# A change to a kernel

A Trainium2 kernel in Tile. Each change is traced through the code before it is run; then its result is given, and at the end why.

## The inputs

From the reference program:

~~~python
D_MODEL = 1024
BATCH = 1
SEQ = 512
DEPTH = 1
N_MEM = 256
GM_GROUPS = 4
GM_DIM = 128
GM_CHUNK = 128
GM_WIDTH = GM_GROUPS * GM_DIM
DN_HEADS = 4
DN_DK = 128
DN_DV = 128
DN_CHUNK = 64
CONV_W = 4
DN_QK = DN_HEADS * DN_DK
DN_V = DN_HEADS * DN_DV
MIX_WIDTH = GM_WIDTH + DN_V
D_FF = 4 * D_MODEL
XA_HEADS = 4
XA_DIM = D_MODEL // XA_HEADS
EPS = 1e-6
IN_SIZES = (GM_WIDTH, GM_WIDTH, DN_QK, DN_QK, DN_V, DN_V, DN_HEADS, DN_HEADS)
D_IN = 2 * GM_WIDTH + 2 * DN_QK + 2 * DN_V + 2 * DN_HEADS
PLE_DIM = 256
ML_HEADS = 4
ML_DQK = 128
ML_DV = 256
ML_CONV = 4
ML_CHUNK = 64
SW_Q_HEADS = 16
SW_KV_HEADS = 4
SW_HEAD_DIM = 64
SW_WINDOW = 128
D_FF_2 = 4 * D_MODEL
ML_QK_W = ML_HEADS * ML_DQK
ML_V_W = ML_HEADS * ML_DV
SW_Q_W = SW_Q_HEADS * SW_HEAD_DIM
SW_KV_W = SW_KV_HEADS * SW_HEAD_DIM
SPLIT_SIZES = (2 * ML_QK_W, ML_V_W, ML_V_W, 2 * ML_HEADS, SW_Q_W, SW_KV_W, SW_KV_W, D_MODEL, D_MODEL)
N_IN = sum(SPLIT_SIZES)
_drawn_inputs = setup_inputs
def setup_inputs(seed=0):
    out = dict(first_inputs(seed))
    for name, value in second_inputs(seed + 1).items():
        if name != "x":
            out[name + "_2"] = value
    return out
def setup_inputs(seed=0):
    import zlib
    import numpy as np
    out = dict(_drawn_inputs(seed))
    spreads = {}
    factors = {'norm_mix': 2.988,
     'gm_ln_g': 8.0,
     'gm_ln_b': 8.0,
     'gm_bs': 6.104,
     'dn_onorm': 6.638,
     'norm_xa': 8.0,
     'norm_mem': 8.0,
     'norm_ffn': 10.263,
     'mlstm_norm_g_2': 4.117,
     'sinks_2': 8.0,
     'norm_ple_g_2': 27.26}
    for name, (base, spread) in spreads.items():
        noise = np.random.default_rng([zlib.crc32(name.encode()), seed]).standard_normal(out[name].shape)
        drawn = base * np.exp(spread * noise) if base else spread * noise
        out[name] = __import__('jax').numpy.asarray(drawn.astype(out[name].dtype))
    for name, factor in factors.items():
        out[name] = (out[name] * factor).astype(out[name].dtype)
    return out
~~~

## The kernel

This version passes the check below. Parts that the changes do not touch are left out, as marked.

~~~python
import math
from contextlib import ExitStack
import numpy as np
import concourse.bass as bass
import concourse.tile as tile
from concourse import mybir
F32 = mybir.dt.float32
F32R = mybir.dt.float32r
I32 = mybir.dt.int32
AF = mybir.ActivationFunctionType
ALU = mybir.AluOpType
AX = mybir.AxisListType
PSUM = bass.MemoryType.PSUM
P = 128
KT = 8
T = 512
NB = 4
EPS = 1e-6
NEG = -1.0e30
GC = math.sqrt(2.0 / math.pi)
VEC8 = ["norm_mix", "norm_xa", "norm_mem", "norm_ffn", "norm_final", "norm_mix_g_2",
        "mlstm_norm_g_2", "norm_mlp_g_2", "norm_ple_g_2", "final_norm_g_2"]
VCOL = {n: 8 * i for i, n in enumerate(VEC8)}
C_CONV1 = 8 * len(VEC8)
C_CONV2 = C_CONV1 + 48
C_ONORM = C_CONV2 + 32
NVEC = C_ONORM + 1
ROWS = [("dn_a_log", 4), ("dn_dt_bias", 4), ("b_if_2", 8), ("sinks_2", 16)]
RCOL = {}
# ... lines 30 to 33 left out
NROW = _c
MASKS = ["ident", "upper", "slower", "bd16", "bd32", "m16", "m32", "prev", "cur"]
BMASKS = ["ident16", "half"]
# ... lines 37 to 50 left out
class Kern:
    def __init__(self, tc, ctx, D, out, dbg=None):
        self.tc, self.nc, self.ctx, self.D, self.out = tc, tc.nc, ctx, D, out
        self.dbg = dbg or {}
        self.const = ctx.enter_context(tc.tile_pool(name="const", bufs=1))
        self.wp = ctx.enter_context(tc.tile_pool(name="wp", bufs=3))
        self.sp = ctx.enter_context(tc.tile_pool(name="sp", bufs=1))
        self.tp = ctx.enter_context(tc.tile_pool(name="tp", bufs=2))
        self.pd = ctx.enter_context(tc.tile_pool(name="pd", bufs=3, space=PSUM))
        self.ps = ctx.enter_context(tc.tile_pool(name="ps", bufs=1, space=PSUM))
        self.n = 0
    def uid(self, s):
        self.n += 1
        return f"{s}_{self.n}"
    def dump(self, name, ap):
        if name in self.dbg:
            self.nc.sync.dma_start(self.dbg[name], ap)
    def slot(self, i, shape, dt=F32):
        return (self.sp if i < 9 else self.sp2).tile(shape, dt, tag=f"S{i}", name=self.uid(f"S{i}"))
    def t(self, pool, shape, tag, dt=F32, bufs=None):
        return pool.tile(shape, dt, tag=tag, name=self.uid(tag), bufs=bufs)
    def psd(self):
        return self.pd.tile([P, T], F32, tag="d", name=self.uid("psd"))
    def psc(self, tag, bufs=None):
        return self.pc.tile([P, T], F32, tag=tag, name=self.uid(tag), bufs=bufs)
    def psums(self):
        return self.tc.tile_pool(name=self.uid("pc"), bufs=2, space=PSUM)
    def pss(self):
        return self.ps.tile([P, T], F32, tag="s", name=self.uid("pss"))
    def pair(self, sl, dt=F32R):
        a, b = (self.slot(i, [P, 4, T], dt) for i in sl)
        return [a[:, k] for k in range(4)] + [b[:, k] for k in range(4)]
    def mask(self, n):
        return self.masks[:, MASKS.index(n), :]
    def maskb(self, n, b=4):
        i = MASKS.index(n)
        return self.masks[:, i:i + 1, :].broadcast_to([P, b, P])
    def bmask(self, n):
        i = BMASKS.index(n)
        return self.bmasks[:, i:i + 1, :]
    def vcol(self, name, k):
        c = VCOL[name] + k
        return self.vec[:, c:c + 1]
    def row(self, name, w):
        return self.rows[:, RCOL[name]:RCOL[name] + w]
    def setup(self):
        nc, D = self.nc, self.D
        self.x = self.const.tile([P, KT, T], F32, name="x_fm")
        self.vec = self.const.tile([P, NVEC], F32, name="vec")
        nc.scalar.dma_start(self.vec, D["vec"])
        self.w0 = self.wgran("w_in_u", 0)
        for k in range(KT):
            nc.scalar.dma_start(self.x[:, k], D["x"][:, k])
        self.rows = self.const.tile([P, NROW], F32, name="rows")
        nm = len(MASKS) * P
        mt = self.const.tile([P, nm + 32 * len(BMASKS)], F32, name="masks")
# ... lines 107 to 110 left out
        self.ones = self.const.tile([P, P], F32, name="ones")
        nc.vector.memset(self.ones, 1.0)
        for c in (VCOL["mlstm_norm_g_2"],):
            nc.vector.tensor_scalar(out=self.vec[:, c:c + 8], in0=self.vec[:, c:c + 8], scalar1=0.5, scalar2=None, op0=ALU.mult)
        c0, c1 = C_CONV1, C_CONV2 + 32
        nc.vector.tensor_scalar(out=self.vec[:, c0:c1], in0=self.vec[:, c0:c1], scalar1=0.5, scalar2=None, op0=ALU.mult)
    def rsqrt(self, pool, v, n, tag):
        nc = self.nc
        i = self.t(pool, [P, n], tag + "i", I32)
        y = self.t(pool, [P, n], tag + "y")
        t = self.t(pool, [P, n], tag + "t")
        nc.vector.tensor_scalar(out=i, in0=v.bitcast(I32), scalar1=1, scalar2=None, op0=ALU.logical_shift_right)
        nc.vector.tensor_scalar(out=y.bitcast(I32), in0=i, scalar1=-1, scalar2=0x5f3759df, op0=ALU.mult, op1=ALU.add)
        for _ in range(3):
            nc.vector.tensor_tensor(out=t, in0=y, in1=y, op=ALU.mult)
            nc.vector.scalar_tensor_tensor(out=t, in0=t, scalar=-0.5, in1=v, op0=ALU.mult, op1=ALU.mult)
            nc.vector.scalar_tensor_tensor(out=y, in0=t, scalar=1.5, in1=y, op0=ALU.add, op1=ALU.mult)
        return y
    def softplus(self, pool, z, n, tag):
        nc = self.nc
        m = lambda s: self.t(pool, [P, n], tag + s)
        e, s, w, a = m("e"), m("s"), m("w"), m("a")
        nc.vector.tensor_scalar(out=s, in0=z, scalar1=-1.0, scalar2=None, op0=ALU.mult)
# ... lines 134 to 146 left out
    def wload(self, src, kt, n):
        nc = self.nc
        raw = self.t(self.wp, [P, kt, n], "wr", bufs=2)
        nc.sync.dma_start(raw, src)
        hi = self.t(self.wp, [P, kt, n], "wh", F32R)
        lo = self.t(self.wp, [P, kt, n], "wl", F32R)
        nc.scalar.copy(hi, raw)
        nc.vector.tensor_tensor(out=lo, in0=raw, in1=hi.bitcast(F32), op=ALU.subtract)
        return hi, lo
    def wgran(self, name, g, n=256, nk=8):
        src = self.D[name]
        parts = [self.wload(src[g, h], 4, n) for h in range(nk // 4)]
        hi = [parts[k // 4][0][:, k % 4] for k in range(nk)]
        lo = [parts[k // 4][1][:, k % 4] for k in range(nk)]
        return hi, lo
    def mm3(self, ps, ah, al, bh, bl, first, last):
        mm = self.nc.tensor.matmul
        mm(ps, ah, bh, start=first, stop=False)
        mm(ps, ah, bl, start=False, stop=False)
        mm(ps, al, bh, start=False, stop=last)
    def proj_fm(self, w, xh, xl, tiles, evac, ncol=T, pool=None):
        wh, wl = w
        nk = len(xh)
        for j, o in enumerate(tiles):
            ps = self.psd()
            c = slice(j * P, (j + 1) * P)
            for k in range(nk):
                self.mm3(ps[:, :ncol], wh[k][:, c], wl[k][:, c], xh[k], xl[k], k == 0, k == nk - 1)
            evac(o, ps[:, :ncol])
    def proj_fm2(self, w, xh, xl, tiles, evac):
        wh, wl = w
        pss = [self.psd() for _ in tiles]
        nk = len(xh)
        for k in range(nk):
            for j, ps in enumerate(pss):
                c = slice(j * P, (j + 1) * P)
                self.mm3(ps, wh[k][:, c], wl[k][:, c], xh[k], xl[k], k == 0, k == nk - 1)
        for o, ps in zip(tiles, pss):
            evac(o, ps)
    def proj_tm(self, w, xh, xl, n, evac, ntt=NB):
        wh, wl = w
        nk = len(xh)
        for tt in range(ntt):
            ps = self.psd()
            c = slice(tt * P, (tt + 1) * P)
            for k in range(nk):
                self.mm3(ps[:, :n], xh[k][:, c], xl[k][:, c], wh[k][:, :n], wl[k][:, :n], k == 0, k == nk - 1)
            evac(tt, ps[:, :n])
    def split_sb(self, hi, lo, src, scale=None):
        nc = self.nc
        if scale is None:
            nc.scalar.copy(hi, src)
            nc.vector.tensor_tensor(out=lo, in0=src, in1=hi.bitcast(F32), op=ALU.subtract)
        else:
            nc.scalar.activation(hi, src, AF.Copy, scale=scale)
            nc.vector.scalar_tensor_tensor(out=lo, in0=src, scalar=scale, in1=hi.bitcast(F32), op0=ALU.mult, op1=ALU.subtract)
    def sq_acc(self, acc, src, k, scale=None, n=T):
        nc = self.nc
        kw = {} if scale is None else {"scale": scale}
        if k == 0:
            nc.scalar.activation(acc, src, AF.Square, **kw)
        else:
            sq = self.t(self.tp, [P, n], "sq")
            nc.scalar.activation(sq, src, AF.Square, **kw)
            nc.gpsimd.tensor_tensor(out=acc, in0=acc, in1=sq, op=ALU.add)
    def tok_rs(self, acc, tag, ntt=NB, eps=EPS, mul=None):
        nc = self.nc
        ps = self.pss()
        for b in range(ntt):
            nc.tensor.matmul(ps[:, b:b + 1], acc[:, b * P:(b + 1) * P], self.ones[:, 0:1], start=True, stop=True)
        v = self.t(self.tp, [P, ntt], tag + "v")
        nc.vector.tensor_scalar(out=v, in0=ps[:, :ntt], scalar1=1.0 / 1024, scalar2=eps, op0=ALU.mult, op1=ALU.add)
        return self.rsqrt(self.tp, v, ntt, tag)
    def tok_bc(self, rs, tag, ntt=NB, pool=None):
        nc = self.nc
        rb = self.t(self.tp, [P, ntt, P], "e1")
        nc.vector.tensor_copy(rb, rs.rearrange("p (b o) -> p b o", o=1).broadcast_to([P, ntt, P]))
        ps = self.pss()
        for b in range(ntt):
            nc.tensor.transpose(ps[:, b * P:(b + 1) * P], rb[:, b], self.mask("ident"))
        bc = self.t(self.tp, [P, ntt * P], "bc", bufs=1)
        nc.scalar.copy(bc, ps[:, :ntt * P])
        return bc
    def norm_tile(self, k, xh, xl, acc, gname):
        self.split_sb(xh[k], xl[k], self.x[:, k], self.vcol(gname, k))
        self.sq_acc(acc, self.x[:, k], k)
    def new_acc(self):
        return self.t(self.tp, [P, T], "acc", bufs=1)
    def conv_silu(self, ps, rs_bc, col, out):
        nc = self.nc
        xr = self.t(self.tp, [P, T], "e1")
        nc.vector.tensor_tensor(out=xr, in0=ps, in1=rs_bc, op=ALU.mult)
        c = self.t(self.tp, [P, T], "e2")
        w = lambda j: self.vec[:, col + j:col + j + 1]
        nc.scalar.activation(c, xr, AF.Copy, scale=w(3))
        for j in (2, 1, 0):
            s = 3 - j
            nc.vector.scalar_tensor_tensor(out=c[:, s:], in0=xr[:, :T - s], scalar=w(j), in1=c[:, s:], op0=ALU.mult, op1=ALU.add)
        th = self.t(self.tp, [P, T], "sq")
        nc.scalar.activation(th, c, AF.Tanh)
        nc.vector.scalar_tensor_tensor(out=out, in0=th, scalar=1.0, in1=c, op0=ALU.add, op1=ALU.mult)
    def gelu2(self, x, out, n):
        nc = self.nc
        a = self.t(self.tp, [P, n], "e2")
        nc.scalar.activation(a, x, AF.Square)
        nc.vector.tensor_scalar(out=a, in0=a, scalar1=0.044715, scalar2=1.0, op0=ALU.mult, op1=ALU.add)
        nc.vector.tensor_tensor(out=a, in0=a, in1=x, op=ALU.mult)
        nc.scalar.activation(a, a, AF.Tanh, scale=GC)
        nc.vector.scalar_tensor_tensor(out=out, in0=a, scalar=1.0, in1=x, op0=ALU.add, op1=ALU.mult)
    def mixer(self):
        nc, tc, D = self.nc, self.tc, self.D
        xh, xl = self.pair((0, 1)), self.pair((2, 3))
        acc = self.new_acc()
        for k in range(KT):
            self.norm_tile(k, xh, xl, acc, "norm_mix")
        rs = self.tok_rs(acc, "rs")
        bc = self.tok_bc(rs, "bc")
        with tc.tile_pool(name="mx", bufs=2) as mp, self.psums() as self.pc:
            self.mp = mp
            self.gm(xh, xl, rs, bc)
            self.deltanet(xh, xl, rs, bc)
    def gm(self, xh, xl, rs, bc):
        nc, mp = self.nc, self.mp
        gu = self.slot(4, [P, 4, T])
        gw = self.slot(8, [P, 4, T])
        wsT = gw[:, 3].rearrange("p (g t) -> p g t", g=4)
        nc.scalar.dma_start(wsT, self.D["gm_ws"])
        nc.gpsimd.tensor_tensor(out=wsT, in0=wsT, in1=self.maskb("upper"), op=ALU.mult)
        gr = gw[:, 0:3]
        nc.scalar.dma_start(gr, self.D["gm_rows"].broadcast_to([P, 3, T]))
        vs = self.slot(7, [P, NB, 4, P])
        vl = [vs[:, c] for c in range(NB)]
        def ev_u(o, ps):
            xr = self.t(self.tp, [P, T], "e1")
            nc.vector.tensor_tensor(out=xr, in0=ps, in1=bc, op=ALU.mult)
            self.gelu2(xr, gu[:, o], T)
        def ev_v(g2):
            def f(tt, ps):
                xr = self.t(self.tp, [P, 256], "e1")
                nc.scalar.activation(xr, ps, AF.Copy, scale=rs[:, tt:tt + 1])
                v = self.t(self.tp, [P, 2, P], "sq")
                self.gelu2(xr, v.rearrange("p a b -> p (a b)"), 256)
                st = self.t(mp, [P, 2, 6], "gs", bufs=1)
                ag = self.t(mp, [P, 2, 2], "gt")
                for i in range(2):
                    nc.vector.bn_stats(out=st[:, i], in_=v[:, i])
                    nc.vector.bn_aggr(out=ag[:, i], in_=st[:, i])
                ve = self.t(mp, [P, 2], "ge")
                nc.vector.tensor_scalar(out=ve, in0=ag[:, :, 1], scalar1=4.0 * EPS, scalar2=None, op0=ALU.add)
                r = self.rsqrt(mp, ve, 2, "gr")
                dst = vl[tt][:, 2 * g2:2 * g2 + 2]
                for i in range(2):
                    nc.vector.tensor_scalar(out=dst[:, i], in0=v[:, i], scalar1=ag[:, i, 0:1], scalar2=r[:, i:i + 1], op0=ALU.subtract, op1=ALU.mult)
                c = slice(g2 * 256, g2 * 256 + 256)
                d2 = vl[tt].rearrange("p a b -> p (a b)")[:, c]
                nc.gpsimd.tensor_tensor(out=d2, in0=d2, in1=gr[:, 0, c], op=ALU.mult)
                nc.gpsimd.tensor_tensor(out=d2, in0=d2, in1=gr[:, 1, c], op=ALU.add)
            return f
        self.proj_fm2(self.w0, xh, xl, (0, 1), ev_u)
        self.proj_fm(self.wgran("w_in_u", 1), xh, xl, (2, 3), ev_u)
        for g in range(2):
            self.proj_tm(self.wgran("w_in_gv", g), xh, xl, 256, ev_v(g))
        ya_h, ya_l = self.slot(5, [P, 4, T], F32R), self.slot(6, [P, 4, T], F32R)
        for c in range(NB):
            ps = self.pss()
            for g in range(4):
                nc.tensor.matmul(ps[:, g * P:(g + 1) * P], vl[c][:, g], wsT[:, g], start=True, stop=True)
            m = self.t(self.tp, [P, 4, P], "e1")
            cs = slice(c * P, (c + 1) * P)
            nc.vector.tensor_tensor(out=m, in0=ps.rearrange("p (g t) -> p g t", g=4), in1=gr[:, 2].rearrange("p (g t) -> p g t", g=4), op=ALU.add)
            nc.vector.scalar_tensor_tensor(out=m, in0=m, scalar=0.5, in1=gu[:, :, cs], op0=ALU.mult, op1=ALU.mult)
            self.split_sb(ya_h[:, :, cs], ya_l[:, :, cs], m)
        self.ya = ([ya_h[:, k] for k in range(4)], [ya_l[:, k] for k in range(4)])
    def add_res(self, o, ps):
        self.nc.vector.tensor_tensor(out=self.x[:, o], in0=ps, in1=self.x[:, o], op=ALU.add)
    def deltanet(self, xh, xl, rs, bc):
        nc, mp = self.nc, self.mp
        ba = self.t(mp, [P, NB, 8], "ba", bufs=1)
        def ev_gate(c0, n):
            def f(tt, ps):
                r = rs[:, tt:tt + 1]
                if c0 + n > T:
                    nc.vector.tensor_scalar(out=ba[:, tt], in0=ps[:, T - c0:n], scalar1=r, scalar2=None, op0=ALU.mult)
                m = min(n, T - c0)
                g = self.t(self.tp, [P, 260], "e1")[:, :m]
                th = self.t(self.tp, [P, 260], "sq")[:, :m]
                nc.vector.tensor_scalar(out=g, in0=ps[:, :m], scalar1=r, scalar2=0.5, op0=ALU.mult, op1=ALU.mult)
                nc.scalar.activation(th, g, AF.Tanh)
                nc.vector.scalar_tensor_tensor(out=gate[:, tt, c0:c0 + m], in0=th, scalar=1.0, in1=g, op0=ALU.add, op1=ALU.mult)
            return f
        for h in range(4):
            q, k = self.t(mp, [P, T], "dq"), self.t(mp, [P, T], "dk")
            def ev_qk(o, ps, h=h, q=q, k=k):
                self.conv_silu(ps, bc, C_CONV1 + 4 * (4 * o + h), (q, k)[o])
            self.proj_fm(self.wgran("w_in_qk", h), xh, xl, (0, 1), ev_qk)
            if h % 2 == 0:
                v2 = [self.t(mp, [P, T], "dv") for _ in range(2)]
                def ev_v(o, ps, h=h, v2=v2):
                    self.conv_silu(ps, bc, C_CONV1 + 4 * (8 + h + o), v2[o])
                self.proj_fm(self.wgran("w_in_v", h // 2), xh, xl, (0, 1), ev_v)
            if h == 0:
                gate = self.slot(7, [P, NB, T])
                self.proj_tm(self.wgran("w_in_gate", 1, 260), xh, xl, 260, ev_gate(260, 260))
                pr = self.dn_prep(ba)
                self.proj_tm(self.wgran("w_in_gate", 0, 260), xh, xl, 260, ev_gate(0, 260))
                yb_h, yb_l = self.slot(4, [P, 4, T], F32R), self.slot(8, [P, 4, T], F32R)
            self.dn_head(h, q, k, v2[h % 2], pr, gate, yb_h, yb_l)
        for g in range(4):
            self.proj_fm(self.wgran("w_out_a", g, nk=4), *self.ya, (2 * g, 2 * g + 1), self.add_res)
        self.yb = ([yb_h[:, k] for k in range(4)], [yb_l[:, k] for k in range(4)])
    def dn_prep(self, ba):
        nc, mp = self.nc, self.mp
        m = lambda tag: self.t(mp, [P, NB, 4], tag, bufs=1)
        beta, z = m("beta"), m("dz")
        nc.scalar.activation(beta, ba[:, :, 0:4], AF.Tanh, scale=0.5)
        nc.vector.tensor_scalar(out=beta, in0=beta, scalar1=1.0, scalar2=0.5, op0=ALU.add, op1=ALU.mult)
        bias = lambda n: self.row(n, 4).rearrange("p (o h) -> p o h", o=1).broadcast_to([P, NB, 4])
        nc.vector.tensor_tensor(out=z, in0=ba[:, :, 4:8], in1=bias("dn_dt_bias"), op=ALU.add)
        sp = self.softplus(mp, z.rearrange("p b h -> p (b h)"), 16, "sf")
        ea = self.t(mp, [P, 4], "ea", bufs=1)
        nc.scalar.activation(ea, self.row("dn_a_log", 4), AF.Exp)
        g = m("dg")
        nc.vector.scalar_tensor_tensor(out=g, in0=sp.rearrange("p (b h) -> p b h", h=4), scalar=-1.0,
                                       in1=ea.rearrange("p (o h) -> p o h", o=1).broadcast_to([P, NB, 4]), op0=ALU.mult, op1=ALU.mult)
        g2 = g.rearrange("p b h -> p (b h)")
        ps = self.psc("c0")
        nc.tensor.matmul(ps[:, 0:16], self.mask("upper"), g2, start=True, stop=True)
        nc.tensor.matmul(ps[:, 16:32], self.ones, g2, start=True, stop=True)
        dd = self.t(mp, [P, 2, 16], "dd", bufs=1)
        nc.vector.tensor_copy(dd, ps[:, 0:32])
        ee = self.t(mp, [P, 3, NB, 4], "ee", bufs=1)
        e3 = ee.rearrange("p a b h -> p a (b h)")
        nc.scalar.activation(e3[:, 0:2], dd, AF.Exp)
        nc.vector.tensor_tensor(out=dd[:, 0], in0=dd[:, 1], in1=dd[:, 0], op=ALU.subtract)
        nc.scalar.activation(e3[:, 2], dd[:, 0], AF.Exp)
        return dict(beta=beta, g=g, edec=ee[:, 0], edl=ee[:, 1], wl=ee[:, 2])
    def dn_head(self, h, q, k, v, pr, gate, yb_h, yb_l):
        nc, mp = self.nc, self.mp
        V, TT = nc.vector, nc.vector.tensor_tensor
        blk = lambda ap, b: ap[:, b * P:(b + 1) * P]
        col = lambda ap: ap.rearrange("p (b o) -> p b o", o=1).broadcast_to([P, NB, P])
        b4 = lambda tag, bufs=2: self.t(mp, [P, NB, P], tag, bufs=bufs)
        v4 = lambda ps: ps.rearrange("p (b t) -> p b t", b=NB)
        ident = self.mask("ident")
        e = str(h % 2)
        psc = lambda: self.psc("c" + e)
        def transp(src):
            ps = psc()
            for b in range(NB):
                nc.tensor.transpose(blk(ps, b), blk(src, b), ident)
            return ps
        def mm4(lhs, rhs):
            ps = psc()
            for b in range(NB):
                nc.tensor.matmul(blk(ps, b), lhs(b), rhs(b), start=True, stop=True)
            return ps
        ss = self.t(mp, [P, 2, NB], "dss")
        psq = transp(q)
        for b in range(NB):
            nc.scalar.activation(blk(psq, b), blk(psq, b), AF.Square, accum_out=ss[:, 0, b:b + 1])
        psk = transp(k)
        for b in range(NB):
            nc.scalar.activation(blk(psq, b), blk(psk, b), AF.Square, accum_out=ss[:, 1, b:b + 1])
        s2 = ss.rearrange("p a b -> p (a b)")
        V.tensor_scalar(out=s2, in0=s2, scalar1=EPS, scalar2=None, op0=ALU.add)
        r = self.rsqrt(mp, s2, 8, "dr")
        s1 = self.t(mp, [P, NB], "ds1", bufs=1)
        TT(out=s1, in0=r[:, 4:8], in1=r[:, 4:8], op=ALU.mult)
        TT(out=s1, in0=s1, in1=pr["beta"][:, :, h], op=ALU.mult)
        kd = self.t(mp, [P, NB], "dkd", bufs=1)
        TT(out=kd, in0=s1, in1=pr["wl"][:, :, h], op=ALU.mult)
        ri = self.t(mp, [P, NB], "dvi", bufs=1)
        TT(out=ri, in0=ss[:, 1], in1=r[:, 4:8], op=ALU.mult)
        ed = pr["edec"][:, :, h:h + 1]
        slg = b4("slg", 1)
        nc.gpsimd.tensor_tensor(out=slg, in0=self.maskb("slower"), in1=pr["g"][:, :, h:h + 1].broadcast_to([P, NB, P]), op=ALU.mult)
        psD = mm4(lambda b: slg[:, b], lambda b: self.mask("upper"))
        E = slg
        nc.scalar.activation(E, v4(psD), AF.Exp)
        nc.gpsimd.tensor_tensor(out=E, in0=E, in1=self.maskb("upper"), op=ALU.mult)
        TT(out=E, in0=E, in1=col(s1), op=ALU.mult)
        kdec, ked, vt = b4("kdec"), b4("ked"), b4("vt")
        TT(out=ked, in0=v4(psk), in1=ed.broadcast_to([P, NB, P]), op=ALU.mult)
        TT(out=kdec, in0=v4(psk), in1=col(kd), op=ALU.mult)
        psG = mm4(lambda b: blk(k, b), lambda b: blk(k, b))
        M = b4("dM")
        TT(out=M, in0=v4(psG), in1=E, op=ALU.mult)
        psQ = mm4(lambda b: blk(k, b), lambda b: blk(q, b))
        QKT = b4("QKT")
        TT(out=QKT, in0=v4(psQ), in1=E, op=ALU.mult)
        psv = transp(v)
        TT(out=vt, in0=v4(psv), in1=col(ri), op=ALU.mult)
        b32 = lambda tag: self.t(mp, [P, NB, 32], tag + e, bufs=1)
        vn_ = lambda ps, n: ps[:, :NB * n].rearrange("p (b c) -> p b c", b=NB)
        flat = lambda ap: ap.rearrange("p b c -> p (b c)")
        split = lambda ap, c: ap.rearrange("p b (o c) -> p b o c", c=c)
        def mmp(lhs, rhs, n):
            ps = psc()
            for b in range(NB):
                nc.tensor.matmul(ps[:, b * n:(b + 1) * n], lhs[:, b], rhs(b), start=True, stop=True)
            return vn_(ps, n)
        def masked(out, n):
            nc.gpsimd.tensor_tensor(out=out, in0=M, in1=self.maskb(n), op=ALU.mult)
            return out
        Md = masked(b4("dT"), "bd16")
        psL = mmp(Md, lambda b: self.bmask("ident16")[:, 0, :16], 16)
        Lp, Rp = b32("dVb")[:, :, :16], b32("dY")[:, :, :16]
        nc.scalar.copy(Lp, psL)
        Vt, Mo = b4("dV"), b4("dA" + e, 1)
        bl = lambda t, o: t[0:32].rearrange("p b c -> p (b c)")[:, o:o + 256].rearrange("p (r c) -> p r c", r=16)
        Lb, Tb, Ob = bl(Vt, 0), bl(Vt, 256), bl(Mo, 0)
        nc.gpsimd.memset(Tb, 0.0)
        nc.gpsimd.memset(flat(Tb)[:, 0::17], 1.0)
        for b in range(NB):
            nc.sync.dma_start(Lb[8 * b:8 * b + 8], Lp[:, b])
        for j in range(15):
            n, m = 15 - j, j + 1
            nc.vector.tensor_tensor(out=Ob[:, :n, :m], in0=Lb[:, m:, j:m].broadcast_to([32, n, m]),
               in1=Tb[:, j:m, :m].broadcast_to([32, n, m]), op=ALU.mult)
            nc.vector.tensor_tensor(out=Tb[:, m:, :m], in0=Tb[:, m:, :m], in1=Ob[:, :n, :m], op=ALU.subtract)
        for b in range(NB):
            nc.sync.dma_start(Rp[:, b], Tb[8 * b:8 * b + 8])
        T_ = b32("dTb")
        TT(out=split(T_, 16), in0=split(Rp, 16).broadcast_to([P, NB, 2, 16]),
           in1=split(self.bmask("half"), 16).broadcast_to([P, NB, 2, 16]), op=ALU.mult)
        Md = masked(Md, "m16")
        masked(Mo, "m32")
        for lv, Mx in ((16, Md), (32, Mo)):
            psY = mmp(Mx, lambda b: T_[:, b], 32)
            Vb = b32("dVb")
            V.transpose(flat(Vb), flat(T_))
            nc.vector.tensor_tensor(out=split(Vt, 32), in0=split(Vb, 32).broadcast_to([P, NB, 4, 32]),
               in1=split(self.maskb("bd32"), 32), op=ALU.mult)
            Y = b32("dY")
            nc.scalar.copy(Y, psY)
            Z = mmp(Vt, lambda b: Y[:, b], 32)
            if lv == 16:
                TT(out=T_, in0=T_, in1=Z, op=ALU.subtract)
        Zs, Zt = b32("dY"), b32("dVb")
        nc.scalar.activation(Zs, Z, AF.Copy, scale=-1.0)
        V.transpose(flat(Zt), flat(Zs))
        for i in (0, 64):
            nc.scalar.copy(Vt[i:i + 32, :, i + 32:i + 64], Zt[i + 32:i + 64])
        Tt = Md
        ps = psc()
# ... lines 492 to 497 left out
        A = b4("dA" + e, 1)
# ... lines 499 to 502 left out
        TT(out=Vt[0:64, :, 64:128], in0=Vt[0:64, :, 64:128], in1=v4(psV)[0:64, :, 0:64], op=ALU.subtract)
        psu = mm4(lambda b: Vt[:, b], lambda b: vt[:, b])
        up, wT = b4("up"), b4("wT")
        nc.scalar.copy(up, v4(psu))
        psw = mm4(lambda b: ked[:, b], lambda b: Vt[:, b])
        nc.scalar.copy(wT, v4(psw))
        o = b4("do", 1)
        S = None
        for b in range(NB):
# ... lines 512 to 519 left out
            if b < NB - 1:
                ps2 = psc()
                nc.tensor.matmul(ps2[:, :P], kdec[:, b], vn, start=True, stop=True)
                S = self.t(mp, [P, P], "dS" + e)
                if b == 0:
                    V.tensor_copy(S, ps2[:, :P])
                else:
                    V.scalar_tensor_tensor(out=S, in0=S0, scalar=pr["edl"][:, b, h:h + 1], in1=ps2[:, :P], op0=ALU.mult, op1=ALU.add)
            ps3 = psc()
            nc.tensor.matmul(ps3[:, :P], QKT[:, b], vn, start=True, stop=True)
# ... lines 530 to 545 left out
        TT(out=sc, in0=sc, in1=f, op=ALU.mult)
        nc.gpsimd.tensor_tensor(out=o, in0=o, in1=gate[:, :, h * P:(h + 1) * P], op=ALU.mult)
        TT(out=o, in0=o, in1=col(sc), op=ALU.mult)
        psy = psc()
        for b in range(NB):
            nc.tensor.transpose(blk(psy, b), o[:, b], ident)
        self.split_sb(yb_h[:, h], yb_l[:, h], psy, self.vec[:, C_ONORM:C_ONORM + 1])
    def w_out1(self):
        xh, xl = self.pair((9, 10)), self.pair((11, 12))
        acc = self.new_acc()
        def ev(o, ps):
            self.add_res(o, ps)
            self.norm_tile(o, xh, xl, acc, "norm_xa")
        for g in range(4):
            self.proj_fm(self.wgran("w_out_b", g, nk=4), *self.yb, (2 * g, 2 * g + 1), ev)
        self.dump("x1", self.x)
        return xh, xl, acc
    def memory(self):
        nc = self.nc
        M = 256
        mh, ml = self.slot(0, [P, KT, M], F32R), self.slot(1, [P, KT, M], F32R)
        acc = self.t(self.tp, [P, M], "acc", bufs=1)
        for k in range(KT):
# ... lines 569 to 572 left out
        rs = self.tok_rs(acc, "rsm", 2)
        bc = self.tok_bc(rs, "bcm", 2)
        ah, al = [mh[:, k] for k in range(KT)], [ml[:, k] for k in range(KT)]
        kh, kl = self.slot(2, [P, KT, M], F32R), self.slot(3, [P, KT, M], F32R)
        def ev_k(o, ps):
            t = self.t(self.tp, [P, M], "e1")
            nc.vector.tensor_tensor(out=t, in0=ps, in1=bc, op=ALU.mult)
            self.split_sb(kh[:, o], kl[:, o], t)
        for g in range(4):
            self.proj_fm(self.wgran("xa_wk", g), ah, al, (2 * g, 2 * g + 1), ev_k, ncol=M)
        vh, vl = self.slot(5, [P, 2, 1024], F32R), self.slot(6, [P, 2, 1024], F32R)
        def ev_v(g):
            def f(tt, ps):
                c = slice(256 * g, 256 * g + 256)
                self.split_sb(vh[:, tt, c], vl[:, tt, c], ps, rs[:, tt:tt + 1])
            return f
        for g in range(4):
            self.proj_tm(self.wgran("xa_wv", g), ah, al, 256, ev_v(g), ntt=2)
        return kh, kl, vh, vl
    def xattn(self, xh, xl, acc, mem):
# ... lines 593 to 597 left out
        with self.tc.tile_pool(name="xa", bufs=2) as xp, self.psums() as self.pc:
# ... lines 599 to 602 left out
            for h in range(4):
                q = self.slot((0, 1, 7, 4)[h], [P, 4, T], F32R)
                def ev_q(o, ps, q=q):
                    self.split_sb(q[:, o], q[:, 2 + o], ps)
                self.proj_fm(self.wgran("xa_wq", h), xh, xl, (0, 1), ev_q)
                qs.append(q)
                pT = self.t(xp, [P, 4, T], "pT", F32R)
# ... lines 610 to 632 left out
                for o in range(2):
# ... lines 634 to 637 left out
                    if o == 0:
                        O = self.slot((0, 1, 7, 4)[h], [P, 4, T], F32R)
# ... lines 640 to 642 left out
        xh, xl = self.pair((9, 10)), self.pair((11, 12))
        acc = self.new_acc()
        def ev(o, ps):
            self.add_res(o, ps)
            self.norm_tile(o, xh, xl, acc, "norm_ffn")
        for g in range(4):
            self.proj_fm(self.wgran("xa_wo", g), oh, ol, (2 * g, 2 * g + 1), ev)
        self.dump("x2", self.x)
        return xh, xl, acc
    def ffn(self, w1, w2, xh, xl, acc, evac):
        nc = self.nc
        rs = self.tok_rs(acc, "rs")
        bc = self.tok_bc(rs, "bc")
        H = {}
        def up(q):
            s = (0, 1, 2, 3) if q % 2 == 0 else (4, 5, 6, 7)
            hh, hl = self.pair(s[:2]), self.pair(s[2:])
            def ev(o, ps):
                t = self.t(self.tp, [P, T], "e1")
                nc.vector.scalar_tensor_tensor(out=t, in0=ps, scalar=0.0, in1=bc, op0=ALU.max, op1=ALU.mult)
                nc.scalar.activation(t, t, AF.Square)
                self.split_sb(hh[o], hl[o], t)
            for g in range(4):
                self.proj_fm(self.wgran(w1, 4 * q + g), xh, xl, (2 * g, 2 * g + 1), ev)
            H[q] = hh, hl
        def down(q, ev):
            for g in range(4):
                self.proj_fm(self.wgran2(w2, 4 * q + g), *H[q], (2 * g, 2 * g + 1), ev)
        up(0)
        up(1)
# ... lines 673 to 678 left out
    def wgran2(self, name, g):
        return self.wgran(name, g)
    def between(self):
        nc = self.nc
# ... lines 683 to 685 left out
        xh, xl = self.pair((0, 1)), self.pair((2, 3))
        acc, acc2 = self.new_acc(), None
        def ev(o, ps):
            nonlocal acc2
            if o == 0:
                acc2 = self.slot(9, [P, T])
            self.add_res(o, ps)
            self.split_sb(xh[o], xl[o], self.x[:, o], g12[:, o:o + 1])
            self.sq_acc(acc, self.x[:, o], o)
            self.sq_acc(acc2, self.x[:, o], o, scale=self.vcol("norm_final", o))
        def fin():
# ... lines 697 to 706 left out
            nc.vector.tensor_tensor(out=r2, in0=r2, in1=r1, op=ALU.mult)
            b1 = self.tok_bc(r1, "bc")
            for k in range(KT):
                nc.vector.scalar_tensor_tensor(out=self.x[:, k], in0=self.x[:, k], scalar=self.vcol("norm_final", k), in1=b1, op0=ALU.mult, op1=ALU.mult)
            bc = self.tok_bc(r2, "bc")
            self.dump("x4", self.x)
            return xh, xl, r2, bc
        return ev, fin
    def mixer2(self, xh, xl, rs, bc):
        nc, tc = self.nc, self.tc
        with tc.tile_pool(name="sw0", bufs=1) as s0:
            yaf = [self.slot(i, [P, 4, T]) for i in (4, 5)]
            ksw = self.t(s0, [P, 2, T], "ksw")
            ga = [self.t(s0, [P, 4, T], f"G{i}") for i in range(2)]
            with tc.tile_pool(name="ml", bufs=2) as mp, self.psums() as self.pc:
                self.mp = mp
                self.mlstm(xh, xl, rs, bc, yaf)
            vhl = self.slot(8, [P, NB, 4, P], F32R)
            def ev_k(o, ps):
                nc.vector.tensor_tensor(out=ksw[:, o], in0=ps, in1=bc, op=ALU.mult)
            def ev_v(tt, ps):
                p4 = ps.rearrange("p (j d) -> p j d", j=4)
                self.split_sb(vhl[:, tt, :, 0:64], vhl[:, tt, :, 64:128], p4, rs[:, tt:tt + 1])
            self.proj_fm(self.wgran("w_in_ks", 0), xh, xl, (0, 1), ev_k)
            self.proj_tm(self.wgran("w_in_vs", 0), xh, xl, 256, ev_v)
            ybf = [self.slot(i, [P, 4, T]) for i in (6, 7)]
            with tc.tile_pool(name="sw", bufs=2) as mp, self.psums() as self.pc:
                self.mp = mp
                self.swa(xh, xl, rs, ksw, vhl, ybf)
            def ev_g(dst):
                def f(o, ps):
                    t = self.t(self.tp, [P, T], "e1")
                    nc.vector.tensor_tensor(out=t, in0=ps, in1=bc, op=ALU.mult)
                    nc.scalar.activation(dst[o // 4][:, o % 4], t, AF.Tanh, scale=0.5)
                return f
            for g in range(4):
                self.proj_fm(self.wgran("w_in_ga", g), xh, xl, (2 * g, 2 * g + 1), ev_g(ga))
            with tc.tile_pool(name="sgb", bufs=1) as sgb:
                gb = [self.t(sgb, [P, 4, T], f"H{i}") for i in range(2)]
                for g in range(4):
                    self.proj_fm(self.wgran("w_in_gb", g), xh, xl, (2 * g, 2 * g + 1), ev_g(gb))
                ah, al = self.pair((0, 1)), self.pair((2, 3))
                for k in range(KT):
                    self.split_sb(ah[k], al[k], yaf[k // 4][:, k % 4])
                def ev_a(o, ps):
                    g = ga[o // 4][:, o % 4]
                    nc.vector.scalar_tensor_tensor(out=g, in0=g, scalar=1.0, in1=ps, op0=ALU.add, op1=ALU.mult)
                for g in range(4):
                    self.proj_fm(self.wgran("w_br_a", g), ah, al, (2 * g, 2 * g + 1), ev_a)
                bh = self.pair((4, 5))
                t0, t1 = (self.t(sgb, [P, 4, T], f"L{i}", F32R) for i in range(2))
# ... lines 758 to 761 left out
                def ev_b(o, ps):
                    t = self.t(self.tp, [P, T], "e1")
                    nc.vector.scalar_tensor_tensor(out=t, in0=gb[o // 4][:, o % 4], scalar=1.0, in1=ps, op0=ALU.add, op1=ALU.mult)
                    nc.gpsimd.tensor_tensor(out=t, in0=t, in1=ga[o // 4][:, o % 4], op=ALU.add)
                    self.split_sb(mh[o], ml[o], t)
                for g in range(4):
                    self.proj_fm(self.wgran("w_br_b", g), bh, bl, (2 * g, 2 * g + 1), ev_b)
        return mh, ml
    def mlstm(self, xh, xl, rs, bc, yaf):
        nc, mp = self.nc, self.mp
        gt = self.t(mp, [P, NB, 8], "gt", bufs=1)
        pr = None
        W = 258
        for h in range(4):
            ov = self.slot(6 + h % 2, [P, NB, 514])
            tho, va = ov[:, :, 0:256], ov[:, :, 256:514]
            def ev_o(tt, ps, tho=tho):
                r = rs[:, tt:tt + 1]
                n = ps.shape[-1]
                if n > 256:
                    nc.vector.scalar_tensor_tensor(out=gt[:, tt], in0=ps[:, 256:264], scalar=r, in1=self.row("b_if_2", 8), op0=ALU.mult, op1=ALU.add)
                nc.scalar.activation(tho[:, tt], ps[:, 0:256], AF.Tanh, scale=rsh[:, tt:tt + 1])
            if h == 0:
                rsh = self.t(mp, [P, NB], "rsh", bufs=1)
                nc.vector.tensor_scalar(out=rsh, in0=rs, scalar1=0.5, scalar2=None, op0=ALU.mult)
                self.proj_tm(self.wgran("w_in_o0", 0, 264), xh, xl, 264, ev_o)
                pr = self.ml_prep(gt)
            else:
                self.proj_tm(self.wgran("w_in_o", h - 1), xh, xl, 256, ev_o)
            q, k = self.t(mp, [P, T], "mq"), self.t(mp, [P, T], "mk")
            def ev_qk(o, ps, h=h, q=q, k=k):
                self.conv_silu(ps, bc, C_CONV2 + 4 * (4 * o + h), (q, k)[o])
            self.proj_fm(self.wgran("w_in_qk2", h), xh, xl, (0, 1), ev_qk)
            nc.gpsimd.memset(va[:, :, 256:W], 1.0)
            def ev_v(tt, ps, va=va):
                nc.scalar.activation(va[:, tt, 0:256], ps, AF.Copy, scale=rs[:, tt:tt + 1])
            self.proj_tm(self.wgran("w_in_v2", h), xh, xl, 256, ev_v)
            self.ml_head(h, q, k, va, tho, pr, yaf)
    def ml_prep(self, gt):
        nc, mp = self.nc, self.mp
        TT, TS = nc.vector.tensor_tensor, nc.vector.tensor_scalar
        m = lambda tag: self.t(mp, [P, NB, 4], tag, bufs=1)
        z = m("z")
        TS(out=z, in0=gt[:, :, 4:8], scalar1=-1.0, scalar2=None, op0=ALU.mult)
        sp = self.softplus(mp, z.rearrange("p b h -> p (b h)"), 16, "sf")
        nc.vector.tensor_scalar(out=sp, in0=sp, scalar1=-1.0, scalar2=None, op0=ALU.mult)
        ps = self.psc("m0")
# ... lines 809 to 845 left out
    def ml_head(self, h, q, k, va, tho, pr, yaf):
        nc, mp = self.nc, self.mp
        TT, TS, STT = nc.vector.tensor_tensor, nc.vector.tensor_scalar, nc.vector.scalar_tensor_tensor
        W = 258
        ident = self.mask("ident")
        ev = str(h % 2)
        psc = lambda: self.psc("m" + ev)
        blk = lambda ap, b: ap[:, b * P:(b + 1) * P]
        v4 = lambda ps: ps.rearrange("p (b t) -> p b t", b=NB)
        hc = lambda n: pr[n][:, :, h:h + 1]
        rb = self.t(mp, [P, NB, P], "E" + ev)
        nc.vector.tensor_copy(rb, hc("rm").broadcast_to([P, NB, P]))
# ... lines 858 to 860 left out
        E = self.t(mp, [P, NB, P], "E" + ev)
        for tt in range(NB):
            TS(out=E[:, tt], in0=pR[:, tt], scalar1=pr["c"][:, tt, h:h + 1], scalar2=0.0, op0=ALU.subtract, op1=ALU.max)
        nc.scalar.activation(E, E, AF.Exp, scale=-1.0)
        nc.gpsimd.tensor_tensor(out=E, in0=E, in1=self.maskb("upper"), op=ALU.mult)
# ... lines 866 to 868 left out
        PT = self.t(mp, [P, NB, P], "PT", bufs=1)
# ... lines 870 to 877 left out
        C = None
        for tt in range(NB):
            be, al = pr["be"][:, tt, h:h + 1], pr["al"][:, tt, h:h + 1]
            pX = psc()
            nc.tensor.matmul(pX[:, :W], PT[:, tt], va[:, tt], start=True, stop=True)
# ... lines 883 to 887 left out
            if tt < NB - 1:
                pK = psc()
                nc.tensor.matmul(pK[:, :W], kw[:, tt], va[:, tt], start=True, stop=True)
                Cn = self.t(mp, [P, W], "C" + ev)
                nc.scalar.activation(Cn, pK[:, :W], AF.Copy, scale=pr["dB"][:, tt, h:h + 1])
                if tt > 0:
                    STT(out=Cn, in0=C, scalar=pr["dA"][:, tt, h:h + 1], in1=Cn, op0=ALU.mult, op1=ALU.add)
                C = Cn
            junk = self.t(mp, [P, 256], "junk" + ev, bufs=1)
            nc.scalar.activation(junk, hh[:, tt, 0:256], AF.Square, accum_out=ss[:, tt:tt + 1])
        den, rd = self.t(mp, [P, NB], "den"), self.t(mp, [P, NB], "rd")
        STT(out=rd, in0=hh[:, :, 256], scalar=-1.0, in1=hh[:, :, 256], op0=ALU.mult, op1=ALU.max)
        TT(out=rd, in0=rd, in1=pr["em"][:, :, h], op=ALU.max)
        nc.vector.reciprocal(rd, rd)
        TT(out=ss, in0=ss, in1=rd, op=ALU.mult)
# ... lines 903 to 915 left out
    def swa(self, xh, xl, rs, ksw, vhl, ybf):
        nc, mp = self.nc, self.mp
        TT, TS, STT = nc.vector.tensor_tensor, nc.vector.tensor_scalar, nc.vector.scalar_tensor_tensor
# ... lines 919 to 924 left out
        for j in range(4):
            qs = self.t(mp, [P, 4, T], "qs", F32R)
            def ev_q(o, ps, qs=qs):
                for a in range(2):
                    n, f = half[a], half[1 - a]
                    e = 2 * o + a
                    nc.scalar.copy(qs[n, e], ps[n])
                    TT(out=qs[f, e], in0=ps[n], in1=qs[n, e].bitcast(F32), op=ALU.subtract)
            self.proj_fm(self.wgran("w_in_qs", j), xh, xl, (0, 1), ev_q)
            kd = self.t(mp, [P, 2, T], "kd", F32R, bufs=1)
            n, f = half[j % 2], half[1 - j % 2]
# ... lines 936 to 941 left out
            for nb in range(NB):
# ... lines 943 to 945 left out
                L = [self.t(mp, [P, 2, 256], "lg", bufs=4) for _ in range(2)]
# ... lines 947 to 985 left out
    def tail(self):
        nc = self.nc
        xh, xl = self.pair((0, 1)), self.pair((2, 3))
        acc = self.new_acc()
        def ev(o, ps):
            self.add_res(o, ps)
            self.norm_tile(o, xh, xl, acc, "norm_ple_g_2")
        def ple():
            self.dump("x6", self.x)
            raw = self.slot(9, [P, 2, T])
            nc.sync.dma_start(raw, self.D["p"])
            ph = self.slot(10, [P, 4, T], F32R)
            for i in range(2):
                self.split_sb(ph[:, i], ph[:, 2 + i], raw[:, i])
            pp = [self.slot(i, [P, 4, T]) for i in (11, 12)]
            def ev_p(o, ps):
                nc.scalar.copy(pp[o // 4][:, o % 4], ps)
            for g in range(4):
                w = self.wload(self.D["w_ple_proj"][g], 2, 256)
                self.proj_fm(([w[0][:, i] for i in range(2)], [w[1][:, i] for i in range(2)]),
                             [ph[:, i] for i in range(2)], [ph[:, 2 + i] for i in range(2)], (2 * g, 2 * g + 1), ev_p)
            rs = self.tok_rs(acc, "rs")
            bc = self.tok_bc(rs, "bc")
            acc3 = self.new_acc()
            def ev_g(o, ps, c=slice(0, T)):
                x = self.x[:, o, c]
                n = x.shape[-1]
                t = self.t(self.tp, [P, n], "e1")
                nc.vector.tensor_tensor(out=t, in0=ps, in1=bc[:, c], op=ALU.mult)
                nc.scalar.activation(t, t, AF.Tanh, scale=0.5)
                nc.vector.scalar_tensor_tensor(out=t, in0=t, scalar=1.0, in1=pp[o // 4][:, o % 4, c], op0=ALU.add, op1=ALU.mult)
                nc.vector.scalar_tensor_tensor(out=x, in0=t, scalar=0.5, in1=x, op0=ALU.mult, op1=ALU.add)
                self.sq_acc(acc3[:, c], x, o, n=n)
                nc.scalar.activation(x, x, AF.Copy, scale=self.vcol("final_norm_g_2", o))
            for g in range(3):
                self.proj_fm(self.wgran("w_ple_gate", g), xh, xl, (2 * g, 2 * g + 1), ev_g)
            wh, wl = self.wgran("w_ple_gate", 3)
            for h in range(2):
                c = slice(256 * h, 256 * h + 256)
                xs = [[a[:, c] for a in y] for y in (xh, xl)]
                self.proj_fm((wh, wl), *xs, (6, 7), lambda o, ps: ev_g(o, ps, c), ncol=256)
                ps = self.pss()
                for b in range(2):
# ... lines 1029 to 1042 left out
def body(tc, D, out, dbg=None):
    with ExitStack() as ctx:
        K = Kern(tc, ctx, D, out, dbg)
# ... lines 1046 to 1048 left out
        with tc.tile_pool(name="sp2", bufs=1) as K.sp2:
# ... lines 1050 to 1055 left out
        with tc.tile_pool(name="sp3", bufs=1) as K.sp2:
            xh, xl = K.pair((9, 10)), K.pair((11, 12))
            acc = K.new_acc()
            def ev(o, ps):
                K.nc.vector.scalar_tensor_tensor(out=K.x[:, o], in0=ps, scalar=0.5, in1=K.x[:, o], op0=ALU.mult, op1=ALU.add)
                K.norm_tile(o, xh, xl, acc, "norm_mlp_g_2")
            for g in range(4):
                K.proj_fm(K.wgran("w_out_2", g), mh, ml, (2 * g, 2 * g + 1), ev)
            K.dump("x5", K.x)
            ev, ple = K.tail()
            K.ffn("w_up_2", "w_down_2", xh, xl, acc, ev)
            ple()
def gran(w, n=256):
    kk, nn = w.shape
    return np.ascontiguousarray(w.reshape(kk // 512, 4, P, nn // n, n).transpose(3, 0, 2, 1, 4))
def fm(a):
    return np.ascontiguousarray(a.T.reshape(-1, P, a.shape[0]).transpose(1, 0, 2))
def colpack(v):
    return v.reshape(-1, P).T
def layout(i):
    a = {n: np.asarray(v) for n, v in i.items()}
    sq = lambda n: a[n][0]
    o = {}
    o["x"], o["mem"], o["p"] = fm(a["x"][0]), fm(a["mem"][0]), fm(a["p_2"][0, 0])
# ... lines 1080 to 1087 left out
    o["w_in_u"], o["w_in_gv"] = gran(w[:, 0:512]), gran(w[:, 512:1024])
    perm = lambda q, k: np.concatenate([b[:, h * P:(h + 1) * P] for h in range(4) for b in (q, k)], axis=1)
    o["w_in_qk"] = gran(perm(w[:, 1024:1536], w[:, 1536:2048]))
    o["w_in_v"] = gran(w[:, 2048:2560])
    o["w_in_gate"] = gran(w[:, 2560:3080], 260)
    o["gm_ws"] = np.ascontiguousarray(sq("gm_ws").transpose(2, 0, 1))
    o["gm_rows"] = np.concatenate([a[n].reshape(1, 1, -1) for n in ("gm_ln_g", "gm_ln_b", "gm_bs")], axis=1)
# ... lines 1095 to 1110 left out
def kernel(**inputs):
# ... lines 1112 to 1116 left out
    for n, v in lay.items():
        arrays[f"in_{n}_dram"] = v
        D[n] = nc.dram_tensor(f"in_{n}_dram", v.shape, mybir.dt.from_np(v.dtype), kind="ExternalInput").ap()
    out = nc.dram_tensor("out_0_dram", (P, KT, T), F32, kind="ExternalOutput").ap()
# ... lines 1121 to 1126 left out
~~~

## The check

Each version is built for the chip and then run in the instruction-level simulator with its race detector on. The run must end, and the outputs must be finite and agree with the reference within bounds. A version can fail by a data race, a semaphore race, a deadlock, NaN or inf, wrong values, a read of memory that it has not written, or a refusal by the build. The simulator fills memory that was never written with NaN and refuses most reads of bytes that still belong to an earlier tile. Tile gives a tile its slot at its first write; tiles of one tag take their slots in the order in which the code first writes them, while other ready work may be reordered; a deadlock over slots is found when the kernel is built.

## Change 1, to the kernel above

~~~diff
--- before.py
+++ after.py
@@ -334,25 +334,41 @@
                 nc.scalar.activation(th, g, AF.Tanh)
                 nc.vector.scalar_tensor_tensor(out=gate[:, tt, c0:c0 + m], in0=th, scalar=1.0, in1=g, op0=ALU.add, op1=ALU.mult)
             return f
-        for h in range(4):
-            q, k = self.t(mp, [P, T], "dq"), self.t(mp, [P, T], "dk")
-            def ev_qk(o, ps, h=h, q=q, k=k):
-                self.conv_silu(ps, bc, C_CONV1 + 4 * (4 * o + h), (q, k)[o])
-            self.proj_fm(self.wgran("w_in_qk", h), xh, xl, (0, 1), ev_qk)
-            if h % 2 == 0:
-                v2 = [self.t(mp, [P, T], "dv") for _ in range(2)]
-                def ev_v(o, ps, h=h, v2=v2):
-                    self.conv_silu(ps, bc, C_CONV1 + 4 * (8 + h + o), v2[o])
-                self.proj_fm(self.wgran("w_in_v", h // 2), xh, xl, (0, 1), ev_v)
-            if h == 0:
-                gate = self.slot(7, [P, NB, T])
-                self.proj_tm(self.wgran("w_in_gate", 1, 260), xh, xl, 260, ev_gate(260, 260))
-                pr = self.dn_prep(ba)
-                self.proj_tm(self.wgran("w_in_gate", 0, 260), xh, xl, 260, ev_gate(0, 260))
-                yb_h, yb_l = self.slot(4, [P, 4, T], F32R), self.slot(8, [P, 4, T], F32R)
-            self.dn_head(h, q, k, v2[h % 2], pr, gate, yb_h, yb_l)
-        for g in range(4):
+        qk, v = {}, {}
+        def do_qk(h):
+            qk[h] = self.t(mp, [P, T], "dq"), self.t(mp, [P, T], "dk")
+            self.proj_fm(self.wgran("w_in_qk", h), xh, xl, (0, 1),
+                         lambda o, ps: self.conv_silu(ps, bc, C_CONV1 + 4 * (4 * o + h), qk[h][o]))
+        def do_v(h):
+            for o in range(2):
+                v[h + o] = self.t(mp, [P, T], "dv")
+            self.proj_fm(self.wgran("w_in_v", h // 2), xh, xl, (0, 1),
+                         lambda o, ps: self.conv_silu(ps, bc, C_CONV1 + 4 * (8 + h + o), v[h + o]))
+        def do_gate(g):
+            self.proj_tm(self.wgran("w_in_gate", g, 260), xh, xl, 260, ev_gate(260 * g, 260))
+        def do_wa(g):
             self.proj_fm(self.wgran("w_out_a", g, nk=4), *self.ya, (2 * g, 2 * g + 1), self.add_res)
+        def do_head(h):
+            self.dn_head(h, *qk[h], v[h], pr, gate, yb_h, yb_l)
+        do_qk(0)
+        do_v(0)
+        gate = self.slot(7, [P, NB, T])
+        do_gate(1)
+        pr = self.dn_prep(ba)
+        yb_h, yb_l = self.slot(4, [P, 4, T], F32R), self.slot(8, [P, 4, T], F32R)
+        do_head(0)
+        do_qk(1)
+        do_head(1)
+        do_gate(0)
+        do_wa(0)
+        do_wa(1)
+        do_qk(2)
+        do_v(2)
+        do_head(2)
+        do_wa(2)
+        do_qk(3)
+        do_head(3)
+        do_wa(3)
         self.yb = ([yb_h[:, k] for k in range(4)], [yb_l[:, k] for k in range(4)])
     def dn_prep(self, ba):
         nc, mp = self.nc, self.mp
~~~

### Trace

1. Hunk by hunk; there is a single hunk, in `deltanet`.
 - The `for h in range(4)` loop is replaced by closures `do_qk`, `do_v`, `do_gate`, `do_wa`, `do_head` and dicts `qk`, `v`. Tags touched: "dq", "dk", "dv" in `mp` (bufs=2), plus the weight tags "wr", "wh", "wl" and PSUM tag "d".
 - `ev_qk` and `ev_v`, with default arguments, become lambdas that capture `h` of the closure.
 - `ev_gate(260, 260)` and `ev_gate(0, 260)` become `ev_gate(260 * g, 260)`.
 - Call order: the second gate projection, `do_gate(0)`, goes from before head 0 to after head 1. Buffer: `gate`, slot S7, shape [128, 4, 512].
 - The four `w_out_a` granules move from after head 3: 0 and 1 after head 1, 2 after head 2, 3 after head 3. They read `self.ya` (S5, S6) and update `self.x`.
 - `yb_h, yb_l` (S4, S8) are created before head 0, as earlier.

2. Closures. Does late binding give the wrong head? Each `h` is a parameter of `do_qk` or `do_v`, so each call has its own. `proj_fm` calls `evac(o, ps[:, :ncol])` inside the call, so the lambda runs while `h` is current. For `do_qk(1)`, o=0 uses column `C_CONV1 + 4`, and o=1 uses `C_CONV1 + 4 * 5`. These equal the old values. `do_v(2)` with o=1 uses `4 * (8 + 2 + 1)`, i.e. head 3, and writes `v[3]`, which `do_head(3)` reads. That closes the indices.

3. Names. `do_head` refers to `pr`, `gate`, `yb_h`, `yb_l`, all locals of `deltanet`. They are assigned before the first `do_head(0)`. `ev_gate`'s inner `f` also takes `gate` from the enclosing scope, and `gate = self.slot(7, ...)` precedes `do_gate(1)`. No name is unbound.

4. Rotation of the two-slot tags. "dq" and "dk": one pair per head; the third pair comes in `do_qk(2)`, after `do_head(0)` has read the first pair. "dv": two tiles at `do_v(0)`, two more at `do_v(2)`, after heads 0 and 1 have been traced. Releases therefore come before the reuse in code order, and no circular slot wait appears.

5. Gate columns, by hand. For `do_gate(1)`: c0=260, n=260. `c0 + n` is 520 > 512, so `ba[:, tt]` takes `ps[:, 252:260]`, 8 columns, and m = min(260, 252) = 252. The write is `gate[:, tt, c0:c0 + m]`, i.e. columns 260 to 511, for tt = 0..3. `dn_prep(ba)` follows and has its input. For `do_gate(0)`: c0=0, m=260, columns 0 to 259. The weight layout `gran(w[:, 2560:3080], 260)` makes granule 0 columns 0..259 and granule 1 columns 260..519, so the index matches the destination.

6. Who reads `gate`, and when? The line in `dn_head` is `nc.gpsimd.tensor_tensor(out=o, in0=o, in1=gate[:, :, h * P:(h + 1) * P], op=ALU.mult)`. By head:
 - h=0 reads columns 0..127.
 - h=1 reads columns 128..255.
 - h=2 reads columns 256..383, partly from granule 0 (256..259) and partly from granule 1.
 - h=3 reads columns 384..511.
 In the new order, `do_gate(1)` alone precedes `do_head(0)`. So at head 0 columns 0..127 of the new `gate` tile have no writer. The same holds for head 1 at columns 128..255. Does any other printed line fill them? The only write to `gate` is the `scalar_tensor_tensor` in `ev_gate`; nothing clears the tile. The suspicion stands.

7. Could scheduling place `do_gate(0)` before head 0's read? The write is later in code than the read of the same bytes, so the tracked dependence is write-after-read: the write waits for the read. The reordering goes the wrong way on every schedule.

8. What do those bytes hold? `gate` takes S7 at its first write, in `do_gate(1)`. The previous S7 tile is `vs` in `gm`, [128, 4, 4, 128], which has the same 8 KiB per partition. `ev_v` wrote all of it: `dst` covers groups 0..1 for g2=0 and 2..3 for g2=1, for each tt. S7 is in the `sp` pool with bufs=1, so the addresses are the same. Columns 0..255 of each `gate` block therefore still hold the normalized values of `vs`, an earlier tile. They are finite rather than NaN, but they belong to the earlier tile, and most reads of such bytes are refused by the simulator. Were the refusal absent, heads 0 and 1 would multiply by wrong numbers, and the values would be wrong in `yb_h[:, 0:2]`.

9. Remaining places. `do_wa(g)` reads `self.ya`, written in `gm`, which ended before `deltanet`; the S5 and S6 tiles are not replaced inside `deltanet`. `add_res` updates `x[:, o]` for o = 2g, 2g+1, each once, and nothing printed in the deltanet path reads `self.x`: `xh, xl` were split earlier in `mixer`. `wgran(..., nk=4)` gives 4 weight tiles and `proj_fm` uses `len(xh)` = 4. No fault there.

10. `do_gate(0)` after head 1: it skips the `ba` branch, since 0 + 260 is not above 512, so `ba` is not overwritten. Its "e1" and "sq" tiles of [128, 260] belong to the same shared tags as before. `w_in_gate` granule 0 is loaded through the same `wload`, with the same shapes. Heads 2 and 3 would have all their columns.

11. Operand legality and space. No new instruction is added; GpSimd's `gate` operand is in SBUF, and the Trainium skill's PSUM page forbids GpSimd only PSUM operands. No tile grows, so no space sum is needed. Left-out lines in `dn_head` precede the gate multiply and cannot fill `gate` unless they write it under that name; the verdict rests on the printed writer.

12. Weighing. The single fault found is certain on every schedule: head 0's output multiply reads columns 0..127 of S7 before `do_gate(0)` produces them, while the bytes are still those of `vs`. It is met at head 0, ahead of any comparison of outputs, so the read of another tile's data should come first; wrong values would be the consequence only if that read were let through. The forecast is a failure by a read of memory not written under that tile.

Verdict before the run: it reads memory that it has not written, or goes out of bounds (chance of passing: 3 in 100).

### Result

The version read memory that it had not written, or went out of bounds.

~~~text
RuntimeError: Attempt to read data for sbuf tensor S7_184_1048 (id: 171) accessed memory that's potentially conflicting with
  - S7_30_188 (line 69, 
~~~

## Trying a fix

Steps 6 to 8 found it: `S7_184_1048` (id 171) is `gate`, and the conflicting `S7_30_188` (line 69, where the message is cut) is `vs`. A repair must write columns 0 to 259 before head 0; only `do_gate(0)` does, so that call moves up.

~~~diff
--- before.py
+++ after.py
@@ -356,9 +356,9 @@
         do_gate(1)
         pr = self.dn_prep(ba)
+        do_gate(0)
         yb_h, yb_l = self.slot(4, [P, 4, T], F32R), self.slot(8, [P, 4, T], F32R)
         do_head(0)
         do_qk(1)
         do_head(1)
-        do_gate(0)
         do_wa(0)
         do_wa(1)
~~~

With both granules projected, columns 0 to 511 of `gate` have writers before head 0 reads any. The `w_out_a` granules stay between the heads, as the change intended. No tile is added or enlarged. What remains is the interleaving itself: two more heads' worth of "dq", "dk" and "dv" rotation alternates with "wr", "wh", "wl" and "d" tiles, but every reuse follows its last reader in code order. A hidden second fault is unlikely. Chance of passing: 94 in 100.

The patched version passed the check.

The run confirms that writing columns 0 to 259 before head 0 removes the refused read; the patched version was not run on a chip. It cures the fault and gives up only the late place of `do_gate(0)`. Not all the `w_out_a` granules stay between the heads: `do_wa(0)` to `do_wa(2)` do, and `do_wa(3)` comes after the last head. Nor must all of columns 0 to 259 be written before head 0, which reads only 0 to 127; the one call writes them all. By the code, before `do_gate(1)` would also do. "two more heads' worth" is false: "dq", "dk" and "dv" still get four tiles each.

## Why change 1 failed

The deciding rule is the stated check: most reads of bytes that still belong to an earlier tile are refused. Before the change, both gate projections stood ahead of the first `dn_head`, so each column of `gate` had its writer before its reader.

A chip would be harmed too (not run): by the code, heads 0 and 1 would be multiplied by finite stale `vs` values.

The trace in hindsight. The forecast was right. Steps 5 and 6 decided it; step 7 closed the escape by reordering. The recount holds: 520 > 512, m=252, 8 columns for `ba`, 8 KiB.

Two side statements are false. Step 1 lets all four `w_out_a` granules move; granule 3 stays after head 3. Step 9: "nothing printed in the deltanet path reads `self.x`"; `add_res` itself reads `in1=self.x[:, o]`. Each `o` is read there once, by its own update, so the conclusion stands, and the patched version passed with those calls where the change put them.

Step 11 rests partly on left-out lines of `dn_head`; the result settles that doubt, since the read was refused.

To carry over. When a projection that fills a shared tile by column ranges is moved past its consumers, set the columns each granule writes against the columns each consumer slices, in the new order; here granule 1 covered 260 to 511 while head 0 read 0 to 127.
